# A change to a kernel

A Trainium2 kernel in Tile for eight cores. Each change is traced through the code before it is run; then its result is given, and at the end why.

## The inputs

From the reference program:

~~~python
D_MODEL = 2048
BATCH = 1
SEQ = 256
DEPTH = 1
GLA_WIDTH = D_MODEL // 2
ATT_WIDTH = D_MODEL - GLA_WIDTH
MIX_WIDTH = GLA_WIDTH + ATT_WIDTH
GLA_HEADS = 4
GLA_DV = GLA_WIDTH // GLA_HEADS
GLA_DK = GLA_DV // 2
GLA_QK = GLA_HEADS * GLA_DK
GLA_GATE_RANK = 16
GLA_GATE_TAU = 16.0
GLA_CHUNK = 64
ATT_HD = 128
ATT_HEADS = ATT_WIDTH // ATT_HD
DIL_CONFIGS = ((128, 1), (512, 4), (2048, 16))
ATT_BLOCK = 128
ROPE_THETA = 10000.0
D_FF = 5632
FFN_RESIDUAL_WEIGHT = 0.5
EPS = 1e-6
IN_SIZES = (GLA_QK, GLA_QK, GLA_WIDTH, GLA_GATE_RANK, GLA_WIDTH, ATT_WIDTH, ATT_WIDTH, ATT_WIDTH)
D_IN = sum(IN_SIZES)
kernel_name = "hymba_gla_dilated_macaron_layer"
_drawn_inputs = setup_float32
def setup_float32(seed: int = 0) -> dict:
    key = jax.random.key(0)
    ks = jax.random.split(key, 20)
    f32 = jnp.float32
    def w(k_, shape, fan_in):
        return jax.random.normal(k_, shape, f32) * (fan_in ** -0.5)
    def gain(k_, n):
        return 1.0 + 0.02 * jax.random.normal(k_, (DEPTH, n), f32)
    return {
        "x": jax.random.normal(ks[0], (BATCH, SEQ, D_MODEL), f32),
        "ffn1_norm": gain(ks[1], D_MODEL),
        "ffn1_w_gate": w(ks[2], (DEPTH, D_MODEL, D_FF), D_MODEL),
        "ffn1_w_up": w(ks[3], (DEPTH, D_MODEL, D_FF), D_MODEL),
        "ffn1_w_down": w(ks[4], (DEPTH, D_FF, D_MODEL), D_FF),
        "mix_norm": gain(ks[5], D_MODEL),
        "w_in": w(ks[6], (DEPTH, D_MODEL, D_IN), D_MODEL),
        "gla_gate_up": w(ks[7], (DEPTH, GLA_GATE_RANK, GLA_QK), GLA_GATE_RANK),
        "gla_gate_bias": 0.1 * jax.random.normal(ks[8], (DEPTH, GLA_QK), f32),
        "gla_out_norm": gain(ks[9], GLA_DV),
        "att_q_norm": gain(ks[10], ATT_HD),
        "att_k_norm": gain(ks[11], ATT_HD),
        "w_out": w(ks[12], (DEPTH, MIX_WIDTH, D_MODEL), MIX_WIDTH),
        "ffn2_norm": gain(ks[13], D_MODEL),
        "ffn2_w_gate": w(ks[14], (DEPTH, D_MODEL, D_FF), D_MODEL),
        "ffn2_w_up": w(ks[15], (DEPTH, D_MODEL, D_FF), D_MODEL),
        "ffn2_w_down": w(ks[16], (DEPTH, D_FF, D_MODEL), D_FF),
    }
def setup_float32(seed=0):
    import zlib
    import numpy as np
    out = dict(_drawn_inputs(seed))
    spreads = {}
    factors = {'ffn1_norm': 5.268,
     'mix_norm': 3.346,
     'gla_gate_bias': 3.629,
     'gla_out_norm': 7.094,
     'att_q_norm': 8.0,
     'att_k_norm': 8.0,
     'ffn2_norm': 7.601}
    for name, (base, spread) in spreads.items():
        noise = np.random.default_rng([zlib.crc32(name.encode()), seed]).standard_normal(out[name].shape)
        drawn = base * np.exp(spread * noise) if base else spread * noise
        out[name] = __import__('jax').numpy.asarray(drawn.astype(out[name].dtype))
    for name, factor in factors.items():
        out[name] = (out[name] * factor).astype(out[name].dtype)
    return out
def setup_inputs():
    return {k: jnp.asarray(v).astype(jnp.bfloat16) for k, v in setup_float32(0).items()}
~~~

## The kernel

This version passes the check below. Parts that the changes do not touch are left out, as marked.

~~~python
import math
import numpy as np
import ml_dtypes
import concourse.bass as bass
from concourse import mybir
BF = mybir.dt.bfloat16
F32 = mybir.dt.float32
AF = mybir.ActivationFunctionType
ALU = mybir.AluOpType
AX = mybir.AxisListType
ET = mybir.EngineType
G = [list(range(8))]
C8 = ("core_a", "core_b", "hbm")
EPS = 1e-6
NEG = -1.0e30
T = 128
def input_shard_spec():
    return {
        "ffn1_w_gate": (None, None, C8),
        "ffn1_w_up": (None, None, C8),
        "ffn1_w_down": (None, C8, None),
        "ffn2_w_gate": (None, None, C8),
        "ffn2_w_up": (None, None, C8),
        "ffn2_w_down": (None, None, C8),
        "w_out": (None, None, C8),
        "mix_norm": (None, C8),
        "ffn2_norm": (None, C8),
    }
# ... lines 29 to 65 left out
def kernel(tc, ins, outs):
# ... lines 67 to 73 left out
    PE, V, A, P, S = nc.tensor, nc.vector, nc.scalar, nc.gpsimd, nc.sync
# ... lines 75 to 80 left out
    ):
        def bank(dt=F32):
            return pp.tile([128, 512 if dt == F32 else 1024], dt, tag="bank", name="bank")
        def psv(t, *shape):
            n = int(np.prod(shape))
            v = t[:, 0:n]
            if len(shape) == 2:
                v = v.rearrange("p (a b) -> p a b", a=shape[0])
            elif len(shape) == 3:
                v = v.rearrange("p (a b c) -> p a b c", a=shape[0], b=shape[1])
            return v
        b0 = [bp.tile([128, 2048], BF, name=f"b0_{h}") for h in range(2)]
        b1 = [bp.tile([128, 2048], BF, name=f"b1_{h}") for h in range(2)]
        ss2 = [bp.tile([128, T], F32, name=f"ss2_{h}") for h in range(2)]
        ss3 = [bp.tile([128, T], F32, name=f"ss3_{h}") for h in range(2)]
        wi = wp.tile([128, 16, 784], BF, name="wi")
# ... lines 97 to 103 left out
        xg2 = [t[:].rearrange("p (r j t) -> p r j t", r=8, j=2) for t in b1]
        xg3 = xg2
        fin = [t[:].rearrange("p (r j f) -> p r j f", j=2, r=8) for t in b1]
        xt = [tp.tile([128, 2048], BF, name=f"xt_{h}", tag="s4", bufs=6) for h in range(2)]
        ident = bp.tile([128, 128], BF, name="ident")
        vrow = bp.tile([128, 128], BF, name="vrow")
        vrow2 = bp.tile([128, 128], BF, name="vrow2")
        wgu = wp.tile([128, 16, 1472], BF, tag="wgu", name="wgu1")
        V.memset(ident[:], 1.0)
        V.memset(vrow[:], 0.0)
        P.affine_select(out=ident[:], in_=ident[:], pattern=[[-1, 128]], compare_op=ALU.is_equal, fill=0.0, base=0, channel_multiplier=1)
        A.dma_start(out=vrow[0:16, :], in_=ins["ffn1_norm"][0].rearrange("(k p) -> k p", p=128))
        wz = bp.tile([128, 512], BF, name="wz")
        V.memset(wz[:], 0.0)
        V.memset(vrow2[:], 0.0)
        def warm(n):
            b = bank()
            for i in range(n):
                PE.matmul(b[:], wz[:, 0:128], wz[:], start=i == 0, stop=i == n - 1)
        hist = []
        def ld(o_, i_, pace=None):
            ins_ = S.dma_start(out=o_, in_=i_)
            if pace and len(hist) >= pace:
                tc.add_manual_dep(ins_.ins, hist[-pace].ins.name, mybir.DependencyInfo(mybir.DependencyClass.Sync, mybir.DependencyReason.DATA), reason="pace the queue")
            hist.append(ins_)
        def load_gu(w, gate, up, c, pace=None, n=2):
            gr, ur = (a[0].rearrange("(k p) n -> p k n", p=128) for a in (gate, up))
            ld(w[:, c : c + n, 0:704], gr[:, c : c + n, :], pace)
            ld(w[:, c : c + n, 768:1472], ur[:, c : c + n, :], pace)
        def gu_tails(w, c, n):
            P.tensor_copy(w[:, c : c + n, 704:768], w[:, c : c + n, 1408:1472])
        def load_x(c):
            for h in range(2):
                ld(xt[h][:, 512 * c : 512 * c + 512], x[0, h * T : (h + 1) * T, 512 * c : 512 * c + 512])
# ... lines 138 to 155 left out
        wd = wp.tile([128, 6, 2048], BF, tag="wd", name="wd1")
        P.memset(wd[64:128, 5, :], 0.0)
        xo = bp.tile([128, 2, 256], BF, name="xo")
        guw = bp.tile([128, 128], BF, name="guw")
# ... lines 160 to 177 left out
        bfc = bp.tile([128, 896], BF, name="bfc")
        ftc = bp.tile([128, 640], F32, name="ftc")
# ... lines 180 to 183 left out
        wo = wp.tile([128, 4, 2, 2, 256], BF, name="wo")
        wgu2 = wgu
        wd2 = wd[:].rearrange("p f n -> p (f n)").rearrange("p (r t n) -> p r t n", r=8, t=6)
        def load_wd2():
            w = ins["ffn2_w_down"][0].rearrange("(r k) n -> r k n", r=8)
            for r in range(8):
                ld(wd2[:, r, 0:5, :], w[r, 0:640, :].rearrange("(t p) n -> p t n", p=128), 3)
            ld(wd2[0:64, :, 5, :], w[:, 640:704, :].rearrange("r p n -> p r n"), 3)
        epsc = bp.tile([128, 1], F32, name="epsc")
        P.memset(epsc[:], EPS)
        onec = bp.tile([128, 1], F32, name="onec")
        P.memset(onec[:], 1.0)
        ones_b = bp.tile([128, 128], BF, name="ones_b")
        P.memset(ones_b[:], 1.0)
        ones_hd = bp.tile([128, 128], BF, name="ones_hd")
        P.memset(ones_hd[:], 1.0 / 128)
        ones_dv = bp.tile([128, 128], BF, name="ones_dv")
        P.memset(ones_dv[:], 1.0 / 256)
        ones_f = bp.tile([128, 128], F32, name="ones_f")
        P.memset(ones_f[:], 1.0)
        inv_f = bp.tile([128, 128], F32, name="inv_f")
        P.memset(inv_f[:], 1.0 / (16 * 2048))
        hT = [bp.tile([128, 6, T], BF, name=f"hT_{h}") for h in range(2)]
        for h in range(2):
            P.memset(hT[h][64:128, 5, :], 0.0)
        epsm = bp.tile([128, 128], F32, name="epsm")
        P.memset(epsm[:], EPS / (16 * 2048))
        eps2 = bp.tile([128, 1], F32, name="eps2")
        P.memset(eps2[:], EPS * EPS)
        ropeC = bp.tile([128, 2, 256], F32, name="ropeC")
        ropeS = bp.tile([128, 2, 256], F32, name="ropeS")
        gf = bp.tile([128, 16], F32, name="gf")
        n2f, n3f = gf[:, 0:2], gf[:, 2:4]
        n1 = bp.tile([128, 16], F32, name="n1")
        kz = [bp.tile([128, 2, 128], BF, name=f"kz_{h}") for h in range(2)]
        for h in range(2):
            P.memset(kz[h][:], 0.0)
        def vec_cols(dst, rows):
            bt = bank(BF)
            PE.transpose(bt[:, 0:128], rows[:], ident[:])
            V.tensor_copy(dst[:], bt[:, 0:16])
        def rope_tables():
            V.tensor_scalar_mul(gf[:, 9:10], gf[:, 6:7], 128 ** -0.5)
            for i, c in ((0, 9), (1, 7)):
                V.tensor_scalar_mul(ropeC[:, i, :], cosT, gf[:, c : c + 1])
                V.tensor_scalar_mul(ropeS[:, i, :], sinT, gf[:, c : c + 1])
        cc_cm = tc.collective(replica_groups=G, shared_outs=shared, sems=28)
        with cc_cm as cc:
# ... lines 232 to 249 left out
            def send(dst, src, **kw):
                s = sems.pop()
                n = cc.remote_dma_broadcast_einops(dst, src, remote_sem=s, **kw)
                return lambda: cc.wait_inc(s, n, acquire=[dst])
            def a2a(dst, src):
                return send(dst, src, rearrange="R p S f -> S p R f")
            def ag(dst, src, pat="R p f -> S p R f"):
                return send(dst, src, repeat=pat)
            def rsqrt(dst, src, bias=None, scale=1.0):
                A.activation(dst, src, AF.Ln, bias=(epsc if bias is None else bias)[:, 0:1], scale=scale)
                A.activation(dst, dst, AF.Exp, scale=-0.5)
            xT = [tp.tile([128, 16, T], BF, name=f"xT_{h}", tag="s4", bufs=6) for h in range(2)]
            rb1 = [bp.tile([128, T], F32, name=f"rb1_{h}") for h in range(2)]
            rbh = [bp.tile([128, T], F32, name=f"rbh_{h}") for h in range(2)]
            def xpose(h, q):
                pt = bank(BF)
                pv = psv(pt, 4, T)
                for k in range(4):
                    kt = q * 4 + k
                    PE.transpose(pv[:, k, :], xt[h][:, kt * 128 : (kt + 1) * 128], ident[:])
                V.tensor_tensor(
                    out=xT[h][:, q * 4 : q * 4 + 4, :], in0=pv,
                    in1=n1[:, q * 4 : q * 4 + 4].unsqueeze(2).to_broadcast([128, 4, T]), op=ALU.mult,
                )
            ssx = bp.tile([128, 2], F32, name="ssx")
            def x_ss(h):
                junk = tp.tile([128, 2048], BF, name="junk", tag="s4", bufs=6)
                A.activation(junk[:], xt[h][:], AF.Square, accum_out=ssx[:, h : h + 1])
            dgs = [None, None]
            def x_rstd(h):
                rs = tp.tile([128, 1], F32, name="rs1", tag="c", bufs=8)
                rsqrt(rs[:], ssx[:, h : h + 1], scale=1.0 / 2048)
                dgs[h] = tp.tile([128, 128], F32, name="dg", tag="h", bufs=8)
                V.tensor_scalar_mul(dgs[h][:], ident[:], rs[:, 0:1])
            def x_rstd2():
                b = bank()
                for h in range(2):
                    PE.matmul(b[:, h * T : (h + 1) * T], ones_f[:], dgs[h][:], start=h == 0, stop=h == 1, skip_group_check=True)
                for h in range(2):
                    V.tensor_copy(rb1[h][:], b[:, h * T : (h + 1) * T])
                    V.tensor_scalar_mul(rbh[h][:], rb1[h][:], 0.5)
            def gu_banks():
                return [bank() for _ in range(3)]
            def gu_kt(w, xk, banks, kt):
                f, l = kt == 0, kt == 15
                b0, b1, b2 = banks
                for t in range(10):
                    if t < 4:
                        o_, c = b0[:, t * T : (t + 1) * T], t * 128
                    elif t < 8:
                        o_, c = b1[:, (t - 4) * T : (t - 3) * T], 768 + (t - 4) * 128
                    elif t == 8:
                        o_, c = b2[:, 0:T], 512
                    else:
                        o_, c = b2[:, 2 * T : 3 * T], 768 + 512
                    PE.matmul(o_, w[:, kt, c : c + 128], xk, start=f and t in (0, 4, 8), stop=l and t in (3, 7), skip_group_check=True)
            def gu_tail(w, xk, banks):
                for kt in range(16):
                    PE.matmul(banks[2][:, T : 2 * T], w[:, kt, 640:768], xk(kt), start=False, stop=kt == 15, skip_group_check=True)
            gsil = {}
            def gu_evac(banks, rb, h, part=(0, 1, 2), fin_=True):
                b0, b1, b2 = banks
                for i, (gsrc, usrc) in enumerate(
                    ((b0[:, 0 : 2 * T], b1[:, 0 : 2 * T]), (b0[:, 2 * T : 4 * T], b1[:, 2 * T : 4 * T]), (b2[:, 0 : 2 * T], None))
                ):
                    if i not in part:
                        continue
                    if (h, i) not in gsil:
                        g = tp.tile([128, 2, T], F32, name="gs", tag="f1", bufs=4)
                        V.tensor_tensor(out=g[:], in0=gsrc.rearrange("p (a t) -> p a t", a=2), in1=rb.unsqueeze(1).to_broadcast([128, 2, T]), op=ALU.mult)
                        s = gsil[h, i] = tp.tile([128, 2, T], F32, name="sg", tag="f1", bufs=4)
                        A.activation(s[:], g[:], AF.Silu)
                    if not fin_:
                        continue
                    s = gsil.pop((h, i))
                    if i < 2:
                        V.tensor_tensor(out=hT[h][:, 2 * i : 2 * i + 2, :], in0=s[:], in1=usrc.rearrange("p (a t) -> p a t", a=2), op=ALU.mult)
                    else:
                        V.tensor_tensor(out=hT[h][:, 4, :], in0=s[:, 0, :], in1=b2[:, 2 * T : 3 * T], op=ALU.mult)
                        V.tensor_tensor(out=hT[h][0:64, 5, :], in0=s[0:64, 1, :], in1=b2[64:128, T : 2 * T], op=ALU.mult)
            def down1_f(h, snd, res):
                bs = [[bank() for _ in range(2)] for _ in range(2)]
# ... lines 332 to 341 left out
                for j in range(2):
                    A.copy(snd[:, j, 0:4, :], psv(bs[j][0], 4, T))
                    V.tensor_copy(snd[:, j, 4:8, :], psv(bs[j][1], 4, T))
                    res.append(a2a(recv1[h][:, j], snd[:, j]))
            def down1(h, j, snd, res):
                bs = [bank() for _ in range(2)]
                for f in range(6):
                    for q in range(2):
                        for r in range(4):
                            dt = 2 * (4 * q + r) + j
                            PE.matmul(
                                bs[q][:, r * T : (r + 1) * T], wd[:, f, dt * 128 : (dt + 1) * 128], hT[h][:, f, :],
                                start=f == 0 and r == 0, stop=f == 5 and r == 3, skip_group_check=True,
                            )
                    yield
                A.copy(snd[:, j, 0:4, :], psv(bs[0], 4, T))
                V.tensor_copy(snd[:, j, 4:8, :], psv(bs[1], 4, T))
                res.append(a2a(recv1[h][:, j], snd[:, j]))
            xres = bp.tile([128, 2, 2, T], BF, name="xres")
            x1 = [bp.tile([128, 2, T], F32, name=f"x1_{h}") for h in range(2)]
            def xres_t():
                pt = bank(BF)
                pv = psv(pt, 2, 2, T)
                for h in range(2):
                    for j in range(2):
                        PE.transpose(pv[:, h, j, :], xo[:, h, j * 128 : (j + 1) * 128], ident[:])
                V.tensor_copy(xres[:], pv)
            def send_x(xo_, gains, xgd):
                pay = tp.tile([128, 2, T], BF, name="pay", tag="b5", bufs=6)
                V.tensor_tensor(out=pay[:], in0=xo_[:], in1=gains.unsqueeze(2).to_broadcast([128, 2, T]), op=ALU.mult)
                sq = tp.tile([128, 2, T], BF, name="sq", tag="b5", bufs=6)
                A.activation(sq[:], xo_[:], AF.Square)
                return sq, ag(xgd.rearrange("p r j t -> p r (j t)"), pay[:].rearrange("p j t -> p (j t)"))
            def send_ss(sq, ssd):
                b = bank()
                for j in range(2):
                    PE.matmul(b[:, 0:T], ones_b[:], sq[:, j, :], start=j == 0, stop=j == 1)
                sr = tp.tile([16, T], F32, name="sr", tag="h", bufs=8)
                A.copy(sr[:], b[0:16, 0:T])
                return ag(ssd[:], sr[:], "R p f -> S (R p) f")
            def recv_norm(ssd, rn):
                b = bank()
                PE.matmul(b[:, 0:T], inv_f[:], ssd[:], start=True, stop=False, skip_group_check=True)
                PE.matmul(b[:, T : T + 1], ssd[:], inv_f[:, 0:1], start=False, stop=True, skip_group_check=True)
                rsqrt(rn[:], b[:, 0 : T + 1])
            def sum1(h):
                b = bank()
                bv = psv(b, 2, T)
                for j in range(2):
                    for r in range(8):
                        PE.matmul(bv[:, j, :], ident[:], recv1[h][:, j, r, :], start=j == 0 and r == 0, stop=j == 1 and r == 7, skip_group_check=True)
                t = tp.tile([128, 2, T], F32, name="t1", tag="f1", bufs=4)
                V.tensor_tensor(out=t[:], in0=bv, in1=rbh[h][:].unsqueeze(1).to_broadcast([128, 2, T]), op=ALU.mult)
                V.tensor_tensor(out=x1[h][:], in0=t[:], in1=xres[:, h], op=ALU.add)
                return send_x(x1[h], n2f, xg2[h])
            rn2 = [bp.tile([128, T + 1], F32, name=f"rn2_{h}") for h in range(2)]
            rn3 = [bp.tile([128, T + 1], F32, name=f"rn3_{h}") for h in range(2)]
            vt = [bp.tile([128, 256], BF, name=f"vt_{h}") for h in range(2)]
            glt = [bp.tile([128, 128], BF, name=f"glt_{h}") for h in range(2)]
            for h in range(2):
                P.memset(glt[h][:], 0.0)
            zb = [None, None]
            gates = [None, None]
            def win_d(h):
                b = db_[h] = bank()
                for kt in range(16):
                    xk = xg2[h][:, kt // 2, kt % 2, :]
                    PE.matmul(b[:, 0:272], xk, wi_d[:, kt, :], start=kt == 0, stop=kt == 15)
                    if kt % 4 == 3:
                        yield
            def win_d_evac(h):
                b = db_[h]
                A.activation(glt[h][:, 0:16], b[:, 256:272], AF.Copy, scale=rn2[h][:, T : T + 1])
                A.activation(vt[h][:], b[:, 0:256], AF.Copy, scale=rn2[h][:, T : T + 1])
            db_ = [None, None]
            eb = [None, None]
            def eps_mm(h):
                bq = eb[h] = bank()
                PE.matmul(psv(bq, 4, T), epsm[:], ss2[h][:].unsqueeze(1).to_broadcast([128, 4, T]), start=True, stop=False)
            def win_t(h):
                zb[h] = [bank(), bank()]
                for kt in range(16):
                    xk = xg2[h][:, kt // 2, kt % 2, :]
                    for t in range(4):
                        lw = wi_ab[:, kt, t, :] if t < 2 else wi_c[:, kt, (t - 2) * 128 : (t - 1) * 128]
                        PE.matmul(
                            zb[h][t // 2][:, (t % 2) * T : (t % 2 + 1) * T], lw, xk,
                            start=kt == 0 and t % 2 == 0, stop=kt == 15 and t % 2 == 1, skip_group_check=True,
                        )
                    if kt % 2 == 1:
                        yield
            def gate(h):
                bt = bank(BF)
                PE.transpose(bt[:, 0:T], glt[h][:], ident[:])
                glT = tp.tile([128, T], BF, name="glT", tag="q", bufs=10)
                V.tensor_copy(glT[:], bt[:, 0:T])
                yield
                bl = bank()
                PE.matmul(bl[:, 0:T], guw[:], glT[:], start=True, stop=True)
                a1 = tp.tile([128, T], F32, name="a1", tag="h", bufs=8)
                A.activation(a1[:], bl[:, 0:T], AF.Abs, bias=gf[:, 8:9])
                mn = tp.tile([128, T], F32, name="mn", tag="h", bufs=8)
                V.tensor_scalar(mn[:], bl[:, 0:T], gf[:, 8:9], 0.0, ALU.add, ALU.min)
                A.activation(a1[:], a1[:], AF.Exp, scale=-1.0)
                A.activation(a1[:], a1[:], AF.Ln, bias=onec[:, 0:1])
                yield
                V.tensor_tensor(out=mn[:], in0=mn[:], in1=a1[:], op=ALU.subtract)
                db = tp.tile([128, 3, 2, 64], F32, name="db", tag="f1", bufs=4)
                V.tensor_tensor_scan(out=db[:, 0].rearrange("p c t -> p (c t)"), data0=reset, data1=mn[:], initial=0.0, op0=ALU.mult, op1=ALU.add)
                V.tensor_tensor(out=db[:, 1], in0=db[:, 0], in1=db[:, 0, :, 31:32].to_broadcast([128, 2, 64]), op=ALU.subtract)
                V.tensor_tensor(out=db[:, 2], in0=db[:, 0, :, 63:64].to_broadcast([128, 2, 64]), in1=db[:, 0], op=ALU.subtract)
                yield
                EE = tp.tile([128, 2, 4, T], F32, name="EE", tag="s4", bufs=6)
                E, Er = EE[:, 0], EE[:, 1]
                A.activation(E[:, 0:3], db[:].rearrange("p a c t -> p a (c t)"), AF.Exp, scale=1.0 / 16)
                A.activation(E[:, 3], db[:, 1].rearrange("p c t -> p (c t)"), AF.Exp, scale=-1.0 / 16)
                dec = tp.tile([128, 2], F32, name="dec", tag="c", bufs=8)
                V.tensor_copy(dec[:], E[:, 0].rearrange("p (c t) -> p c t", c=2)[:, :, 63])
                rqs = rn2[h][:, 0:T]
                V.scalar_tensor_tensor(out=Er[:, 0:2], in0=E[:, 0:2], scalar=128 ** -0.5, in1=rqs.unsqueeze(1).to_broadcast([128, 2, T]), op0=ALU.mult, op1=ALU.mult)
                V.tensor_tensor(out=Er[:, 2:4], in0=E[:, 2:4], in1=rqs.unsqueeze(1).to_broadcast([128, 2, T]), op=ALU.mult)
                gates[h] = (Er, dec)
                yield
            qk = [bp.tile([128, 4, T], BF, name=f"qk_{h}") for h in range(2)]
            both = [bp.tile([128, 2, 2, T], BF, name=f"both_{h}") for h in range(2)]
            st_f = bp.tile([128, 256], F32, name="st_f")
            stb = [bp.tile([128, 256], BF, name=f"stb_{i}") for i in range(4)]
            mm = [{}, {}]
            def mix_a(h):
                d = mm[h]
                ts = slice(h * T, (h + 1) * T)
                Er, dec = gates[h]
                zt = tp.tile([128, 2, 4, T], F32, name="zt", tag="s4", bufs=6)
                zs = zt[:, 0]
                A.copy(zs[:, 0:2], psv(zb[h][0], 2, T))
                V.tensor_copy(zs[:, 2:4], psv(zb[h][1], 2, T))
                z4 = zs.rearrange("p (q n) t -> p q n t", q=2)
                sq = tp.tile([128, 4, T], BF, name="sqz", tag="b1", bufs=5)
                A.activation(sq[:], zs, AF.Square)
                t2 = zt[:, 1].rearrange("p (q n) t -> p q n t", q=2)
                for (o0, i0) in ((0, 64), (64, 0)):
                    V.tensor_tensor(
                        out=t2[o0 : o0 + 64], in0=z4[i0 : i0 + 64],
                        in1=ropeS[i0 : i0 + 64, :, ts].unsqueeze(2).to_broadcast([64, 2, 2, T]), op=ALU.mult,
                    )
                d["zt"], d["sq"], d["dec"] = zt, sq, dec
                P.tensor_tensor(out=kz[h][:, 0, 0:64], in0=zs[:, 1, 0:64], in1=Er[:, 2, 0:64], op=ALU.mult)
                if h == 0:
                    P.tensor_tensor(out=kz[h][:, 1, 64:128], in0=zs[:, 1, 64:128], in1=Er[:, 2, 64:128], op=ALU.mult)
                    P.tensor_scalar_mul(kz[h][:, 1, 0:64], kz[h][:, 0, 0:64], dec[:, 1:2])
                rz = d["rz"] = tp.tile([128, 2, T], F32, name="rz", tag="f1", bufs=4)
                P.tensor_tensor(out=rz[:], in0=zs[:, 2:4], in1=rn2[h][:, 0:T].unsqueeze(1).to_broadcast([128, 2, T]), op=ALU.mult)
                for nm, a, e in (("k2", 1, 3), ("q1", 0, 1), ("q3", 0, 0)):
                    d[nm] = tp.tile([128, T], BF, name=nm, tag="q", bufs=10)
                    P.tensor_tensor(out=d[nm][:], in0=zs[:, a], in1=Er[:, e], op=ALU.mult)
            def mix_a2(h):
                d = mm[h]
                ts = slice(h * T, (h + 1) * T)
                z4, t2 = (d["zt"][:, i].rearrange("p (q n) t -> p q n t", q=2) for i in range(2))
                tr = d["tr"] = tp.tile([128, 2, 4, T], F32, name="tr", tag="s4", bufs=6)
                t1 = tr[:, 0].rearrange("p (q n) t -> p q n t", q=2)
                V.tensor_tensor(out=t1, in0=z4, in1=ropeC[:, :, ts].unsqueeze(2).to_broadcast([128, 2, 2, T]), op=ALU.mult)
                V.tensor_tensor(out=t1, in0=t1, in1=t2, op=ALU.add)
            def mix_b(h):
                d = mm[h]
                bq = eb[h]
                PE.matmul(bq[:], ones_hd[:], d["sq"][:].rearrange("p a t -> p (a t)"), start=False, stop=True)
                tr = d["tr"]
                rsqrt(tr[:, 1], psv(bq, 4, T), bias=eps2)
                V.tensor_tensor(out=qk[h][:], in0=tr[:, 0], in1=tr[:, 1], op=ALU.mult)
            def mix_er(h):
                d = mm[h]
                er = d["er"] = tp.tile([128, 2, T], F32, name="er", tag="f1", bufs=4)
                A.activation(er[:], d["rz"][:], AF.Exp, scale=-1.0)
                yield
                A.activation(er[:], er[:], AF.Ln, bias=onec[:, 0:1])
                yield
                A.activation(er[:], er[:], AF.Exp, scale=-1.0)
                yield
            def mix_c0(h):
                d = mm[h]
                nk = (h + 1) * T
                bs = bank()
                sv = psv(bs, 2, nk)
                for n in range(2):
                    PE.matmul(sv[:, n, :], ident[:], mhi[h], start=n == 0, stop=False, skip_group_check=True)
                    PE.matmul(sv[:, n, :], ident[:], mlo[h], start=False, stop=False, skip_group_check=True)
                d["sv"] = sv
            def mix_c(h):
                d = mm[h]
                sv = d["sv"]
                nk = (h + 1) * T
                for n in range(2):
                    for kb in range(h + 1):
                        PE.matmul(sv[:, n, kb * T : (kb + 1) * T], qk[h][:, n, :], qk[kb][:, 2 + n, :], start=False, stop=n == 1 and kb == h, skip_group_check=True)
                m = tp.tile([128, 2], F32, name="m", tag="c", bufs=8)
                V.tensor_reduce(out=m[:], in_=sv, axis=AX.X, op=ALU.max, negate=True)
                p = tp.tile([128, 2, nk], BF, name=f"p{h}", tag="b1", bufs=5)
                l = tp.tile([128, 2], F32, name="l", tag="c", bufs=8)
                for n in range(2):
                    A.activation(p[:, n, :], sv[:, n, :], AF.Exp, bias=m[:, n : n + 1], accum_out=l[:, n : n + 1])
                d["p"], d["l"] = p, l
            def mix_d(h):
                d = mm[h]
                bk = bank(BF)
                n = 2 - h
                for c in range(n):
                    PE.transpose(bk[:, c * T : (c + 1) * T], kz[h][:, c, :], ident[:])
                kk = d["kk"] = tp.tile([128, 2, T], BF, name="kk", tag="b1", bufs=5)
                A.copy(kk[:, 0:n], psv(bk, n, T))
            def mix_d2(h):
                d = mm[h]
                bg = bank()
                PE.matmul(bg[:, 0:T], d["k2"][:], d["q1"][:], start=True, stop=True)
                aT = d["aT"] = tp.tile([128, T], BF, name="aT", tag="q", bufs=10)
                V.tensor_tensor(out=aT[:], in0=bg[:, 0:T], in1=gmask, op=ALU.mult)
            def mix_u(h):
                d = mm[h]
                bu = bank()
                PE.matmul(bu[:, 0:256], d["kk"][:, 0, :], vt[h][:], start=True, stop=True)
                if h == 0:
                    bv = d["bv"] = bank()
                    PE.matmul(bv[:, 0:256], d["kk"][:, 1, :], vt[h][:], start=True, stop=True)
                    A.copy(stb[1][:], bu[:, 0:256])
                    A.copy(stb[2][:], bv[:, 0:256])
                else:
                    V.scalar_tensor_tensor(out=stb[3][:], in0=st_f[:], scalar=d["dec"][:, 0:1], in1=bu[:, 0:256], op0=ALU.mult, op1=ALU.add)
            def mix_e(h):
                d = mm[h]
                nk = (h + 1) * T
                V.reciprocal(d["l"][:], d["l"][:])
                pc = d["pc"] = tp.tile([128, 2, nk], BF, name=f"pc{h}", tag="b1", bufs=5)
                for n in range(2):
                    V.tensor_scalar_mul(pc[:, n, :], d["p"][:, n, :], d["l"][:, n : n + 1])
            def mix_f(h):
                d = mm[h]
                bp_ = bank(BF)
                ptv = psv(bp_, 2, h + 1, T)
                for n in range(2):
                    for kb in range(h + 1):
                        PE.transpose(ptv[:, n, kb, :], d["pc"][:, n, kb * T : (kb + 1) * T], ident[:])
                pT = d["pT"] = tp.tile([128, 2, h + 1, T], BF, name=f"pT{h}", tag="b1", bufs=5)
                V.tensor_copy(pT[:], ptv)
            def mix_g(h):
                d = mm[h]
                bo = bank()
                ov = d["ov"] = psv(bo, 2, T)
                for dv in range(2):
                    ds_ = slice(dv * 128, dv * 128 + 128)
                    PE.matmul(ov[:, dv, :], vt[h][:, ds_], d["aT"][:], start=dv == 0, stop=False, skip_group_check=True)
                    for c in range(2):
                        i = 2 * h + c
                        if i:
                            PE.matmul(ov[:, dv, c * 64 : c * 64 + 64], stb[i][:, ds_], d["q3"][:, c * 64 : c * 64 + 64], start=False, stop=dv == 1 and c == 1, skip_group_check=True)
                so = d["so"] = tp.tile([128, 2, T], BF, name="so", tag="b5", bufs=6)
                A.activation(so[:], ov, AF.Square)
            def mix_og(h):
                d = mm[h]
                V.tensor_tensor(out=d["er"][:], in0=d["er"][:], in1=d["rz"][:], op=ALU.mult)
                og = d["og"] = tp.tile([128, 2, T], F32, name="og", tag="f1", bufs=4)
                for dv in range(2):
                    V.scalar_tensor_tensor(out=og[:, dv], in0=d["ov"][:, dv], scalar=gf[:, 4 + dv : 5 + dv], in1=d["er"][:, dv], op0=ALU.mult, op1=ALU.mult)
            def mix_ro(h):
                d = mm[h]
                br = bank()
                for dv in range(2):
                    PE.matmul(br[:, 0:T], ones_dv[:], d["so"][:, dv, :], start=dv == 0, stop=dv == 1)
                ro = d["ro"] = tp.tile([128, T], F32, name="ro", tag="h", bufs=8)
                rsqrt(ro[:], br[:, 0:T])
            def mix_h(h):
                d = mm[h]
                ba = bank()
                av = psv(ba, 2, T)
                for n in range(2):
                    for kb in range(h + 1):
                        PE.matmul(av[:, n, :], vt[kb][:, n * 128 : n * 128 + 128], d["pT"][:, n, kb, :], start=n == 0 and kb == 0, stop=n == 1 and kb == h, skip_group_check=True)
                V.tensor_tensor(out=both[h][:, 1], in0=d["og"][:], in1=d["ro"][:].unsqueeze(1).to_broadcast([128, 2, T]), op=ALU.mult)
                A.copy(both[h][:, 0], av)
                pay = tp.tile([128, 1, 2, T], BF, name="paym", tag="b5", bufs=6)
                V.tensor_copy(pay[:], both[h][:, bass.ds(vpar, 1)])
                mixw[h] = ag(mixT[h].rearrange("p r j t -> p r (j t)"), pay[:].rearrange("p o j t -> p (o j t)"))
            mixw = [None, None]
            x2 = [bp.tile([128, 2, T], F32, name=f"x2_{h}") for h in range(2)]
            x2w = [None, None]
            x1g = [bp.tile([128, 2, T], F32, name=f"x1g_{h}") for h in range(2)]
            def pre_x2(h):
                V.tensor_tensor(out=x1g[h][:], in0=x1[h][:], in1=n3f.unsqueeze(2).to_broadcast([128, 2, T]), op=ALU.mult)
            def wout(h):
                b = bank()
                bv = psv(b, 2, T)
                for kt in range(16):
                    for j in range(2):
                        PE.matmul(bv[:, j, :], wo[:, kt // 4, (kt // 2) % 2, kt % 2, j * 128 : (j + 1) * 128], mixT[h][:, kt // 2, kt % 2, :], start=kt == 0 and j == 0, stop=kt == 15 and j == 1, skip_group_check=True)
                pay = tp.tile([128, 2, T], BF, name="pay", tag="b5", bufs=6)
                for j in range(2):
                    V.scalar_tensor_tensor(out=pay[:, j], in0=bv[:, j], scalar=n3f[:, j : j + 1], in1=x1g[h][:, j], op0=ALU.mult, op1=ALU.add)
                w = ag(xg3[h].rearrange("p r j t -> p r (j t)"), pay[:].rearrange("p j t -> p (j t)"))
                V.tensor_tensor(out=x2[h][:], in0=x1[h][:], in1=bv, op=ALU.add)
                sq = tp.tile([128, 2, T], BF, name="sq", tag="b5", bufs=6)
                A.activation(sq[:], x2[h][:], AF.Square)
                return sq, w
            rh3 = [bp.tile([128, 1], F32, name=f"rh3_{h}") for h in range(2)]
            x2t = [bp.tile([128, 256], F32, name=f"x2t_{h}") for h in range(2)]
            def x2tok(h):
                xb = tp.tile([128, 2, T], BF, name="x2b", tag="b5", bufs=6)
                V.tensor_copy(xb[:], x2[h][:])
                bt = bank(BF)
                for j in range(2):
                    PE.transpose(bt[:, j * 128 : (j + 1) * 128], xb[:, j, :], ident[:])
                V.tensor_copy(x2t[h][:], bt[:, 0:256])
            def send_h(h):
                return [ag(hall[h][:, c].rearrange("p r t n -> p r (t n)"), hT[h][:, 2 * c : 2 * c + 2, :].rearrange("p t n -> p (t n)")) for c in range(3)]
            def down2(h, j):
                b = bank()
                for c in range(3):
                    for r in range(8):
                        for t in range(2):
                            PE.matmul(
                                b[:, 0:128], hall[h][:, c, r, t, :], wd2[:, r, 2 * c + t, j * 128 : (j + 1) * 128],
                                start=c == 0 and r == 0 and t == 0, stop=c == 2 and r == 7 and t == 1,
                            )
                y = tp.tile([128, 128], BF, name="y", tag="q", bufs=10)
                V.scalar_tensor_tensor(out=y[:], in0=b[:, 0:128], scalar=rh3[h][:, 0:1], in1=x2t[h][:, j * 128 : (j + 1) * 128], op0=ALU.mult, op1=ALU.add)
                return ag(fin[h][:, :, j, :], y[:])
            def store(h):
                S.dma_start(out=out[0, h * T : (h + 1) * T, :], in_=b1[h][:])
            def run(g):
                for _ in g:
                    pass
            def weave(main, side, n=1):
                i = 0
                for _ in main:
                    i += 1
                    if i % n == 0:
                        next(side, None)
            def waits(*ws):
                for w in ws:
                    w()
            vpid = V.partition_id()
            vpar = V.snap(vpid % 2, min_val=0, max_val=1)
            warm(6)
            vec_cols(n1, vrow)
            bk_a, bk_b = gu_banks(), gu_banks()
            def xk1(h):
                return lambda kt: xT[h][:, kt, :]
            nb = [0]
            def bkt(n):
                for _ in range(n):
                    gu_kt(wgu, xT[1][:, nb[0], :], bk_b, nb[0])
                    nb[0] += 1
            xpose(0, 0)
            xpose(1, 0)
            for c in range(0, 16, 2):
                gu_tails(wgu, c, 2)
            target = (1, 2, 3, 4, 5, 6, 6, 7, 8, 8, 9, 9, 10, 10, 11, 11)
            for kt in range(16):
                gu_kt(wgu, xT[0][:, kt, :], bk_a, kt)
                if kt % 4 == 3 and kt < 12:
                    xpose(0, kt // 4 + 1)
                    xpose(1, kt // 4 + 1)
                bkt(target[kt] - nb[0])
                if kt == 11:
                    x_ss(0)
# ... lines 705 to 713 left out
            snd = [tp.tile([128, 2, 8, T], BF, name="snd", tag="s4", bufs=6) for _ in range(2)]
            wa = []
            dA = down1_f(0, snd[0], wa)
            for i in range(6):
                next(dA)
            run(dA)
            bkt(16 - nb[0])
            xres_t()
            gu_tail(wgu, xk1(1), bk_b)
            gu_evac(bk_b, rb1[1][:], 1, (0, 1))
            vec_cols(gf, vrow2)
            gu_evac(bk_b, rb1[1][:], 1, (2,), fin_=False)
            wb = []
            d = down1(1, 0, snd[1], wb)
            next(d)
            next(d)
            waits(*wa)
            sq0, wx0 = sum1(0)
            gu_evac(bk_b, rb1[1][:], 1, (2,))
            A.preload_act_table_set("natural_log_exp_and_others")
            next(d)
            next(d)
            ws0 = send_ss(sq0, ss2[0])
            run(d)
            run(down1(1, 1, snd[1], wb))
            rope_tables()
            pre_x2(0)
            waits(wx0, ws0)
            recv_norm(ss2[0], rn2[0])
            run(win_d(0))
            win_d_evac(0)
            waits(*wb)
            wt = win_t(0)
            next(wt)
            g0 = gate(0)
            next(g0)
            next(wt)
            next(g0)
            next(wt)
            next(g0)
            sq1, wx1 = sum1(1)
            next(g0)
            next(wt)
            next(wt)
            run(wt)
            for c in range(0, 16, 2):
                load_gu(wgu2, ins["ffn2_w_gate"], ins["ffn2_w_up"], c, 3)
            load_wd2()
            mix_a(0)
            mix_a2(0)
            eps_mm(0)
            ws1 = send_ss(sq1, ss2[1])
            mix_b(0)
            waits(wx1, ws1)
            wdd = win_d(1)
            next(wdd)
            mix_d(0)
            next(wdd)
            mix_c0(0)
            mix_u(0)
            mix_er0 = mix_er(0)
            next(mix_er0)
            mix_d2(0)
            next(wdd)
            next(mix_er0)
            mix_c(0)
            run(wdd)
            run(mix_er0)
            mix_g(0)
            recv_norm(ss2[1], rn2[1])
            mix_e(0)
            mix_f(0)
            mix_og(0)
            mix_ro(0)
            win_d_evac(1)
            wt = win_t(1)
            mix_h(0)
            g1 = gate(1)
            next(g1)
            next(wt)
            next(g1)
            next(wt)
            next(g1)
            next(wt)
            next(g1)
            for _ in range(3):
                next(wt)
            waits(mixw[0])
            sqx0, wx0 = wout(0)
            run(wt)
            mix_a(1)
            V.tensor_copy(st_f[:], mm[0]["bv"][:, 0:256])
            mix_a2(1)
            eps_mm(1)
            pre_x2(1)
            mix_c0(1)
            ws0 = send_ss(sqx0, ss3[0])
            mix_b(1)
            mix_er1 = mix_er(1)
            bk_a, bk_b = gu_banks(), gu_banks()
            def xk3(h):
                return lambda kt: xg3[h][:, kt // 2, kt % 2, :]
            waits(wx0, ws0)
            def side():
                mix_d(1)
# ... lines 819 to 822 left out
                next(mix_er1)
                mix_c(1)
                yield
                run(mix_er1)
                mix_g(1)
                yield
                recv_norm(ss3[0], rn3[0])
                mix_e(1)
                yield
# ... lines 832 to 834 left out
                yield
                mix_h(1)
                waits(mixw[1])
                yield
                for c in range(0, 16, 4):
# ... lines 840 to 849 left out
            sqx1, wx1 = wout(1)
            waits(wx1)
            A.preload_act_table_set("silu_and_others")
            V.tensor_scalar_mul(rh3[0][:], rn3[0][:, T : T + 1], 0.5)
            gu_evac(bk_a, rn3[0][:, 0:T], 0)
            wh0 = send_h(0)
            ws1 = send_ss(sqx1, ss3[1])
            waits(*wh0)
            waits(ws1)
            f00 = down2(0, 0)
            for kt in range(16):
# ... lines 861 to 870 left out
            f01 = down2(0, 1)
            waits(*wh1)
            waits(f00, f01)
            store(0)
            f10 = down2(1, 0)
            f11 = down2(1, 1)
            waits(f10, f11)
            store(1)
~~~

## The check

Each version is built for the chip and then run in the instruction-level simulator with its race detector on. The run must end, and the outputs must be finite and agree with the reference within bounds. A version can fail by a data race, a semaphore race, a deadlock, NaN or inf, wrong values, a read of memory that it has not written, or a refusal by the build. The simulator fills memory that was never written with NaN and refuses most reads of bytes that still belong to an earlier tile. Tile gives a tile its slot at its first write; tiles of one tag take their slots in the order in which the code first writes them, while other ready work may be reordered; a deadlock over slots is found when the kernel is built.

## Change 1, to the kernel above

~~~diff
--- before.py
+++ after.py
@@ -210,8 +210,8 @@
         P.memset(epsm[:], EPS / (16 * 2048))
         eps2 = bp.tile([128, 1], F32, name="eps2")
         P.memset(eps2[:], EPS * EPS)
-        ropeC = bp.tile([128, 2, 256], F32, name="ropeC")
-        ropeS = bp.tile([128, 2, 256], F32, name="ropeS")
+        ropeC = bp.tile([128, 2, 256], BF, name="ropeC")
+        ropeS = bp.tile([128, 2, 256], BF, name="ropeS")
         gf = bp.tile([128, 16], F32, name="gf")
         n2f, n3f = gf[:, 0:2], gf[:, 2:4]
         n1 = bp.tile([128, 16], F32, name="n1")
@@ -358,6 +358,7 @@
                 V.tensor_copy(snd[:, j, 4:8, :], psv(bs[1], 4, T))
                 res.append(a2a(recv1[h][:, j], snd[:, j]))
             xres = bp.tile([128, 2, 2, T], BF, name="xres")
+            xrg = bp.tile([128, 2, 2, T], F32, name="xrg")
             x1 = [bp.tile([128, 2, T], F32, name=f"x1_{h}") for h in range(2)]
             def xres_t():
                 pt = bank(BF)
@@ -366,12 +367,9 @@
                     for j in range(2):
                         PE.transpose(pv[:, h, j, :], xo[:, h, j * 128 : (j + 1) * 128], ident[:])
                 V.tensor_copy(xres[:], pv)
-            def send_x(xo_, gains, xgd):
-                pay = tp.tile([128, 2, T], BF, name="pay", tag="b5", bufs=6)
-                V.tensor_tensor(out=pay[:], in0=xo_[:], in1=gains.unsqueeze(2).to_broadcast([128, 2, T]), op=ALU.mult)
-                sq = tp.tile([128, 2, T], BF, name="sq", tag="b5", bufs=6)
-                A.activation(sq[:], xo_[:], AF.Square)
-                return sq, ag(xgd.rearrange("p r j t -> p r (j t)"), pay[:].rearrange("p j t -> p (j t)"))
+            def xres_g():
+                for j in range(2):
+                    P.tensor_scalar_mul(xrg[:, :, j], xres[:, :, j], n2f[:, j : j + 1])
             def send_ss(sq, ssd):
                 b = bank()
                 for j in range(2):
@@ -384,16 +382,24 @@
                 PE.matmul(b[:, 0:T], inv_f[:], ssd[:], start=True, stop=False, skip_group_check=True)
                 PE.matmul(b[:, T : T + 1], ssd[:], inv_f[:, 0:1], start=False, stop=True, skip_group_check=True)
                 rsqrt(rn[:], b[:, 0 : T + 1])
-            def sum1(h):
+            s1b = [None, None]
+            def sum1_pe(h):
                 b = bank()
-                bv = psv(b, 2, T)
+                bv = s1b[h] = psv(b, 2, T)
                 for j in range(2):
                     for r in range(8):
                         PE.matmul(bv[:, j, :], ident[:], recv1[h][:, j, r, :], start=j == 0 and r == 0, stop=j == 1 and r == 7, skip_group_check=True)
+            def sum1(h):
                 t = tp.tile([128, 2, T], F32, name="t1", tag="f1", bufs=4)
-                V.tensor_tensor(out=t[:], in0=bv, in1=rbh[h][:].unsqueeze(1).to_broadcast([128, 2, T]), op=ALU.mult)
+                V.tensor_tensor(out=t[:], in0=s1b[h], in1=rbh[h][:].unsqueeze(1).to_broadcast([128, 2, T]), op=ALU.mult)
+                pay = tp.tile([128, 2, T], BF, name="pay", tag="b5", bufs=6)
+                for j in range(2):
+                    V.scalar_tensor_tensor(out=pay[:, j], in0=t[:, j], scalar=n2f[:, j : j + 1], in1=xrg[:, h, j], op0=ALU.mult, op1=ALU.add)
+                w = ag(xg2[h].rearrange("p r j t -> p r (j t)"), pay[:].rearrange("p j t -> p (j t)"))
                 V.tensor_tensor(out=x1[h][:], in0=t[:], in1=xres[:, h], op=ALU.add)
-                return send_x(x1[h], n2f, xg2[h])
+                sq = tp.tile([128, 2, T], BF, name="sq", tag="b5", bufs=6)
+                A.activation(sq[:], x1[h][:], AF.Square)
+                return sq, w
             rn2 = [bp.tile([128, T + 1], F32, name=f"rn2_{h}") for h in range(2)]
             rn3 = [bp.tile([128, T + 1], F32, name=f"rn3_{h}") for h in range(2)]
             vt = [bp.tile([128, 256], BF, name=f"vt_{h}") for h in range(2)]
@@ -471,10 +477,10 @@
                 d = mm[h]
                 ts = slice(h * T, (h + 1) * T)
                 Er, dec = gates[h]
-                zt = tp.tile([128, 2, 4, T], F32, name="zt", tag="s4", bufs=6)
+                zt = tp.tile([128, 2, 4, T], BF, name="zt", tag="b2", bufs=3)
                 zs = zt[:, 0]
                 A.copy(zs[:, 0:2], psv(zb[h][0], 2, T))
-                V.tensor_copy(zs[:, 2:4], psv(zb[h][1], 2, T))
+                A.copy(zs[:, 2:4], psv(zb[h][1], 2, T))
                 z4 = zs.rearrange("p (q n) t -> p q n t", q=2)
                 sq = tp.tile([128, 4, T], BF, name="sqz", tag="b1", bufs=5)
                 A.activation(sq[:], zs, AF.Square)
@@ -498,7 +504,7 @@
                 d = mm[h]
                 ts = slice(h * T, (h + 1) * T)
                 z4, t2 = (d["zt"][:, i].rearrange("p (q n) t -> p q n t", q=2) for i in range(2))
-                tr = d["tr"] = tp.tile([128, 2, 4, T], F32, name="tr", tag="s4", bufs=6)
+                tr = d["tr"] = tp.tile([128, 2, 4, T], BF, name="tr", tag="b2", bufs=3)
                 t1 = tr[:, 0].rearrange("p (q n) t -> p q n t", q=2)
                 V.tensor_tensor(out=t1, in0=z4, in1=ropeC[:, :, ts].unsqueeze(2).to_broadcast([128, 2, 2, T]), op=ALU.mult)
                 V.tensor_tensor(out=t1, in0=t1, in1=t2, op=ALU.add)
@@ -507,7 +513,9 @@
                 bq = eb[h]
                 PE.matmul(bq[:], ones_hd[:], d["sq"][:].rearrange("p a t -> p (a t)"), start=False, stop=True)
                 tr = d["tr"]
-                rsqrt(tr[:, 1], psv(bq, 4, T), bias=eps2)
+                ln = tp.tile([128, 4, T], F32, name="ln", tag="s4", bufs=6)
+                A.activation(ln[:], psv(bq, 4, T), AF.Ln, bias=eps2[:, 0:1])
+                A.activation(tr[:, 1], ln[:], AF.Exp, scale=-0.5)
                 V.tensor_tensor(out=qk[h][:], in0=tr[:, 0], in1=tr[:, 1], op=ALU.mult)
             def mix_er(h):
                 d = mm[h]
@@ -517,6 +525,7 @@
                 A.activation(er[:], er[:], AF.Ln, bias=onec[:, 0:1])
                 yield
                 A.activation(er[:], er[:], AF.Exp, scale=-1.0)
+                V.tensor_tensor(out=er[:], in0=er[:], in1=d["rz"][:], op=ALU.mult)
                 yield
             def mix_c0(h):
                 d = mm[h]
@@ -562,8 +571,8 @@
                 if h == 0:
                     bv = d["bv"] = bank()
                     PE.matmul(bv[:, 0:256], d["kk"][:, 1, :], vt[h][:], start=True, stop=True)
-                    A.copy(stb[1][:], bu[:, 0:256])
-                    A.copy(stb[2][:], bv[:, 0:256])
+                    V.tensor_copy(stb[1][:], bu[:, 0:256])
+                    V.tensor_copy(stb[2][:], bv[:, 0:256])
                 else:
                     V.scalar_tensor_tensor(out=stb[3][:], in0=st_f[:], scalar=d["dec"][:, 0:1], in1=bu[:, 0:256], op0=ALU.mult, op1=ALU.add)
             def mix_e(h):
@@ -597,7 +606,6 @@
                 A.activation(so[:], ov, AF.Square)
             def mix_og(h):
                 d = mm[h]
-                V.tensor_tensor(out=d["er"][:], in0=d["er"][:], in1=d["rz"][:], op=ALU.mult)
                 og = d["og"] = tp.tile([128, 2, T], F32, name="og", tag="f1", bufs=4)
                 for dv in range(2):
                     V.scalar_tensor_tensor(out=og[:, dv], in0=d["ov"][:, dv], scalar=gf[:, 4 + dv : 5 + dv], in1=d["er"][:, dv], op0=ALU.mult, op1=ALU.mult)
@@ -679,7 +687,7 @@
                     w()
             vpid = V.partition_id()
             vpar = V.snap(vpid % 2, min_val=0, max_val=1)
-            warm(6)
+            warm(4)
             vec_cols(n1, vrow)
             bk_a, bk_b = gu_banks(), gu_banks()
             def xk1(h):
@@ -693,7 +701,7 @@
             xpose(1, 0)
             for c in range(0, 16, 2):
                 gu_tails(wgu, c, 2)
-            target = (1, 2, 3, 4, 5, 6, 6, 7, 8, 8, 9, 9, 10, 10, 11, 11)
+            target = (1, 2, 3, 4, 5, 6, 6, 7, 8, 8, 8, 9, 10, 10, 11, 11)
             for kt in range(16):
                 gu_kt(wgu, xT[0][:, kt, :], bk_a, kt)
                 if kt % 4 == 3 and kt < 12:
@@ -719,15 +727,17 @@
             run(dA)
             bkt(16 - nb[0])
             xres_t()
+            vec_cols(gf, vrow2)
+            xres_g()
             gu_tail(wgu, xk1(1), bk_b)
             gu_evac(bk_b, rb1[1][:], 1, (0, 1))
-            vec_cols(gf, vrow2)
             gu_evac(bk_b, rb1[1][:], 1, (2,), fin_=False)
             wb = []
             d = down1(1, 0, snd[1], wb)
             next(d)
             next(d)
             waits(*wa)
+            sum1_pe(0)
             sq0, wx0 = sum1(0)
             gu_evac(bk_b, rb1[1][:], 1, (2,))
             A.preload_act_table_set("natural_log_exp_and_others")
@@ -743,52 +753,55 @@
             run(win_d(0))
             win_d_evac(0)
             waits(*wb)
+            sum1_pe(1)
             wt = win_t(0)
-            next(wt)
             g0 = gate(0)
             next(g0)
+            sq1, wx1 = sum1(1)
             next(wt)
             next(g0)
             next(wt)
             next(g0)
-            sq1, wx1 = sum1(1)
-            next(g0)
+            next(wt)
+            ws1 = send_ss(sq1, ss2[1])
             next(wt)
             next(wt)
             run(wt)
             for c in range(0, 16, 2):
                 load_gu(wgu2, ins["ffn2_w_gate"], ins["ffn2_w_up"], c, 3)
             load_wd2()
+            next(g0)
             mix_a(0)
             mix_a2(0)
             eps_mm(0)
-            ws1 = send_ss(sq1, ss2[1])
-            mix_b(0)
-            waits(wx1, ws1)
+            mix_c0(0)
+            waits(wx1)
             wdd = win_d(1)
             next(wdd)
+            mix_b(0)
+            next(wdd)
             mix_d(0)
+            mix_er0 = mix_er(0)
+            run(mix_er0)
             next(wdd)
-            mix_c0(0)
+            mix_c(0)
             mix_u(0)
-            mix_er0 = mix_er(0)
-            next(mix_er0)
             mix_d2(0)
-            next(wdd)
-            next(mix_er0)
-            mix_c(0)
             run(wdd)
-            run(mix_er0)
+            waits(ws1)
+            recv_norm(ss2[1], rn2[1])
+            wt = win_t(1)
             mix_g(0)
-            recv_norm(ss2[1], rn2[1])
             mix_e(0)
+            next(wt)
             mix_f(0)
             mix_og(0)
+            next(wt)
             mix_ro(0)
+            mix_h(0)
             win_d_evac(1)
-            wt = win_t(1)
-            mix_h(0)
             g1 = gate(1)
+            next(wt)
             next(g1)
             next(wt)
             next(g1)
@@ -796,11 +809,9 @@
             next(g1)
             next(wt)
             next(g1)
-            for _ in range(3):
-                next(wt)
+            run(wt)
             waits(mixw[0])
             sqx0, wx0 = wout(0)
-            run(wt)
             mix_a(1)
             V.tensor_copy(st_f[:], mm[0]["bv"][:, 0:256])
             mix_a2(1)
~~~

### Trace

1. Hunks, in order.
- `ropeC`/`ropeS`: F32 to BF.
- New `xrg` [128,2,2,T] F32. `send_x` is removed; `xres_g` is added on GpSimd.
- `sum1` is split into `sum1_pe` (one bank, kept in `s1b[h]`) and `sum1`, which sends `pay` before `x1`.
- `zt` and `tr` become BF under tag b2, bufs=3. The copy of `zs[:, 2:4]` moves to ScalarE.
- `mix_b` gains tile `ln` (tag s4).
- The er*rz product moves from `mix_og` to `mix_er`.
- The `stb[1]`, `stb[2]` copies move to VectorE.
- `warm(4)`; one `target` entry goes from 9 to 8.
- `vec_cols(gf, vrow2)` moves earlier; `xres_g()` follows it.
- The issue order from `sum1_pe(1)` to `wout(0)` is rearranged, `waits(ws1)` included.

2. Rope tables. `V.tensor_scalar_mul(ropeC[:, i, :], cosT, ...)` writes both i, 256 columns each, before `mix_a(0)`. In the t2 loop, `z4[i0:i0+64]` and `ropeS[i0:i0+64]` both start at i0 (64, then 0). The Trainium skill's page on VectorE warns that two SBUF inputs starting in different quadrants can lead to a hang; here they share one, and only the output starts elsewhere. Legal.

3. Is `xrg` written before it is read? `xres_t()` fills all of `xres`, `vec_cols(gf, vrow2)` fills gf 0:16, and `xres_g` then writes `xrg[:, :, 0]` and `xrg[:, :, 1]`, which is every element. `sum1(0)` comes later. All operands are SBUF, so GpSimd may take them, and the scalar is a [128,1] column. `gf[:, 9:10]` is still written by `rope_tables` after `vec_cols`. Does the earlier `vec_cols` read `vrow2` before its load? That load is left out; the setup lines precede the main sequence and the tile carries the dependency.

4. `sum1`. Before: pay = (t + xres)*n2. Now: t*n2 + xrg with xrg = xres*n2, the same quantity. The j=0 and j=1 writes cover pay. t is [128,2,T], so `t[:, j]`, `xrg[:, h, j]` and `pay[:, j]` are each [128,T]. `x1[h]` is still written, then `sq` reads it. `s1b[0]` is set by `sum1_pe(0)` after `waits(*wa)`, `s1b[1]` by `sum1_pe(1)` after `waits(*wb)`. No bank is read before its matmuls.

5. Sends and waits. One ag per `sum1` and one per `send_ss` remain, so the number of pops from `sems` is the same, and every core pops in one order. `ws1` used to be waited together with `wx1`. Now `waits(wx1)` precedes `win_d(1)`, which reads only `xg2[1]`, and `waits(ws1)` precedes `recv_norm(ss2[1], rn2[1])`. The other reader, `eps_mm(1)`, comes later still; `eps_mm(0)` reads `ss2[0]`, already waited. Could a core wait on something sent only after its own wait? `sum1(1)` and `send_ss(sq1, ss2[1])` are both issued before `waits(wx1)`, so no.

6. Remote overwrites: `xg3 = xg2`. Can a peer's `wout(0)` land in `b1[0]` while `win_t(0)` still reads it? The peer first waits `mixw[0]`, which needs this core's `mix_h(0)`, which depends through `qk`, the gates and `vt` on every read of `xg2[0]`. For h=1, `wout(1)` needs `mixw[1]`, hence `win_t(1)` and `win_d(1)` everywhere. The chain survives the new order.

7. Generators. `gate` has four yields, and gates[h] is set in the fourth part. g0: one next before `sum1(1)`, two among the wt steps, and the fourth just before `mix_a(0)`. g1: four nexts before `mix_a(1)`. `win_t` yields 8 times; wt for h=0 is stepped 5 times then run, for h=1 6 times then run. `zb` is complete before each `mix_a`. `win_d(1)` is stepped three times then run, ahead of `win_d_evac(1)`, which follows `recv_norm(ss2[1], rn2[1])` and precedes `gate(1)`.

8. er. The product sits before the third yield, so both `run(mix_er0)` and `run(mix_er1)` reach it. `rz` is written in `mix_a`, and `mix_og` reads er afterwards. The product is made once, since the line in `mix_og` is gone. `side` is partly left out, but `run(mix_er1)` is printed before `mix_g(1)`.

9. Slots. b2 first writes: zt0, tr0, zt1, tr1. tr1 needs zt0 or tr0 back; zt0's readers (the GpSimd products, sq, t2, t1) all precede. s4 now sees EE0, ln0, EE1, ln1, each read soon after. b1: sqz0, kk0, p0, pc0, pT0, then sqz1 takes a slot released by `mix_b(0)` or by `mix_u(0)`. f1: t1(1), db0, rz0, er0, og0; og0 follows t1's release after x1. No cycle appears.

10. Banks: eight of them. Around `mix_u(0)`: `db_[1]`, sv, bu, bv make four. Around `mix_f(0)`: `db_[1]`, bv, bo, two zb and the transpose bank make six. During `gate(1)`: bv, two zb and bt or bl. bv lives until the `st_f` copy, as it must. Around the earlier `vec_cols`, three of `bk_b`, four of `down1_f`, xres and gf could reach nine, but the down banks are freed by copies that need no later matmul. PE would only pause.

11. SBUF, bytes per partition.
- Weights: 47104 + 25088 + 24576 + 8192 = 104960.
- b0/b1: 16384; s4: 24576; f1: 6144; b1: 5120; b5: 3072; h: 4096; q: 2560; b2: 6144.
- Other bp tiles come to about 42000, with `xrg` (+2048) offset by the rope tables (-2048).
- Total: about 215100, against about 208 KiB with a 16 KiB descriptor scratch reserved, and about 229376 without.
Does it overflow? Growth is 6144 and the old total about 208900. The pools and any scratch setting are in lines left out, so whether the full reserve applies is not shown. This stays open as the chief risk.

12. Values. bf16 z, rope tables, t1, t2 and 1/rms add roundings before `qk`, which was already bf16. Gains of 8 give logits with spread near 64, so an extra relative error near 2^-9 moves a logit by a few tenths. The attention part is small beside the GLA output (gain 7) and the FFN residual, so the final shift is about a percent or less. `ln` stays F32, and the accumulations stay in PSUM or F32.

13. Operand legality. The `stb` copies read PSUM on VectorE; ScalarE reads `zb[h][1]`. GpSimd takes zs BF with Er F32, all in SBUF, computed in fp32.

14. Weighing. No ordering, slot or naming fault was found. The riskiest new access is the read of `ss2[1]`, closed by `waits(ws1)` ahead of `recv_norm`. Remaining doubts are the space total first, met at build, then the bf16 logits. The forecast is a pass.

Verdict before the run: it passes the check (chance of passing: 70 in 100).

### Result

The version was refused by the build.

~~~text
ValueError: Not enough space for pool "tmp" with 50.75 kb per partition, max_allocated=0 in MemoryType.SB. There was 47.90625 kb per partition left
Pool allocated at kernel.py:88
~~~

## Trying a fix

Step 11 left this overflow open. Its s4, f1, b1, b5, h, q and b2 sizes plus 256 for tag c make 51968 bytes, the message's 50.75 kb; 47.90625 kb is 49056. The repair must recover 2912, so `zt` and `tr` stay BF but return to tag s4, removing b2's 6144.

~~~diff
--- before.py
+++ after.py
@@ -478,5 +478,5 @@
                 ts = slice(h * T, (h + 1) * T)
                 Er, dec = gates[h]
-                zt = tp.tile([128, 2, 4, T], BF, name="zt", tag="b2", bufs=3)
+                zt = tp.tile([128, 2, 4, T], BF, name="zt", tag="s4", bufs=6)
                 zs = zt[:, 0]
                 A.copy(zs[:, 0:2], psv(zb[h][0], 2, T))
@@ -505,5 +505,5 @@
                 ts = slice(h * T, (h + 1) * T)
                 z4, t2 = (d["zt"][:, i].rearrange("p (q n) t -> p q n t", q=2) for i in range(2))
-                tr = d["tr"] = tp.tile([128, 2, 4, T], BF, name="tr", tag="b2", bufs=3)
+                tr = d["tr"] = tp.tile([128, 2, 4, T], BF, name="tr", tag="s4", bufs=6)
                 t1 = tr[:, 0].rearrange("p (q n) t -> p q n t", q=2)
                 V.tensor_tensor(out=t1, in0=z4, in1=ropeC[:, :, ts].unsqueeze(2).to_broadcast([128, 2, 2, T]), op=ALU.mult)
~~~

The pool falls to 45824 bytes, 44.75 kb, below the 47.90625 kb left. The 2048-byte tiles fit the 4096-byte s4 slots. Per half, s4 now holds `EE`, `zt`, `tr` and `ln`, four tiles in six slots, and each has its last read without needing a later s4 tile, so no slot cycle is expected. What remains is a fault the build hid, chiefly the added bf16 roundings before the logits or the tighter bank order. Chance of passing: 80 in 100.

The patched version passed the check.

The run confirms that the pool fits and that no further fault was hidden; it was not run on a chip. The patch cures the overflow and gives up only b2's separate slots. The forecast's "without needing a later s4 tile" is false: the last read of `EE` needs `zt`, that of `zt` writes `tr`, and that of `tr` needs `ln`; six slots hold all four. Untried: b2 at `bufs=2` with a bf16 `xrg`, 3072 bytes less.

## Why change 1 failed

Each tag reserves its own `bufs` slots, each as large as the tag's largest tile; the code's tags and the message's total agree on this. Before the change `zt` and `tr` took their turns in slots already reserved for other tiles. Moving them out freed none of those, since neither that tag's `bufs` nor its largest tile shrank. Halving the dtype therefore saved nothing, while the new tag was added in full.

On a chip. The build refuses this version, so no program exists and nothing reaches a chip.

The trace in hindsight. Step 11 went wrong. It summed "about 215100" against about 208 KiB, already over the limit, then closed with "whether the full reserve applies is not shown", and step 14 forecast a pass. The Trainium skill's SBUF page states about 208 KiB usable after the 16 KiB descriptor scratch, so about 208 KiB was the limit to apply.

The sum also left out tag c and rounded the single tiles. Added exactly, with 32-byte padding, the printed bp tiles other than b0 and b1 come to 42432. With the weights, b0 and b1, and tmp, the total is 215744, which is 2752 over 208 KiB, within 160 bytes of the true shortage. The old total was about 209600 from printed tiles, not 208900, so 6144 more could not fit.

Step 9 listed b2's slots as a matter of reuse order only. Step 12's doubt over the bf16 values is settled for this check by the patched version, which keeps that precision and passes.

To carry over. When a change moves tiles to a new pool tag, add that tag's slots in full and credit nothing for the old tag unless its `bufs` or largest tile shrinks. Then compare the byte total with the roughly 208 KiB per partition that the Trainium skill's SBUF page gives, and let an excess decide the forecast.
